# A change to a kernel

A Trainium2 kernel in Tile for eight cores. Each change is traced through the code before it is run; then its result is given, and at the end why.

## The inputs

From the reference program:

~~~python
D_MODEL = 1024
BATCH = 1
SEQ = 2048
DEPTH = 1
SSM_WIDTH = D_MODEL // 2
SSM_GROUP = 16
SSM_GROUPS = SSM_WIDTH // SSM_GROUP
SSM_STATE = 64
SB_HEAD_DIM = 64
SB_WIDTH = D_MODEL // 2
SB_HEADS = SB_WIDTH // SB_HEAD_DIM
MIX_WIDTH = SSM_WIDTH + SB_WIDTH
IN_WIDTH = SSM_WIDTH + 3 * SB_WIDTH
Q_BLOCK = 128
MEM_LEN = 256
XA_HEADS = 4
XA_HEAD_DIM = 128
XA_WIDTH = XA_HEADS * XA_HEAD_DIM
D_FF = 4 * D_MODEL
NORM_EPS = 1e-6
DT_MIN = 1e-3
DT_MAX = 1e-1
kernel_name = "hymba_s5_stickbreaking_block"
~~~

The reference program's inputs, by name, type and shape, before any split over the cores:

~~~text
x: bfloat16 [1, 2048, 1024]
mem: bfloat16 [1, 256, 1024]
g_mix: bfloat16 [1, 1024]
w_in: bfloat16 [1, 1024, 2048]
ssm_a_re: bfloat16 [1, 32, 64]
ssm_a_im: bfloat16 [1, 32, 64]
ssm_log_dt: bfloat16 [1, 32]
ssm_b_re: bfloat16 [1, 32, 64, 16]
ssm_b_im: bfloat16 [1, 32, 64, 16]
ssm_c_re: bfloat16 [1, 32, 16, 64]
ssm_c_im: bfloat16 [1, 32, 16, 64]
ssm_d: bfloat16 [1, 512]
ssm_w_glu: bfloat16 [1, 512, 512]
sb_g_q: bfloat16 [1, 64]
sb_g_k: bfloat16 [1, 64]
g_out_ssm: bfloat16 [1, 512]
g_out_sb: bfloat16 [1, 512]
w_out: bfloat16 [1, 1024, 1024]
g_xa: bfloat16 [1, 1024]
g_mem: bfloat16 [1, 1024]
xa_w_q: bfloat16 [1, 1024, 512]
xa_w_kv: bfloat16 [1, 1024, 1024]
xa_g_q: bfloat16 [1, 128]
xa_g_k: bfloat16 [1, 128]
xa_w_o: bfloat16 [1, 512, 1024]
g_mlp: bfloat16 [1, 1024]
w_up: bfloat16 [1, 1024, 4096]
w_down: bfloat16 [1, 4096, 1024]
~~~

## The kernel

This version passes the check below.

~~~python
import numpy as np
import ml_dtypes
import concourse.bass as bass
from concourse import mybir
F32 = mybir.dt.float32
F16 = mybir.dt.float16
BF16 = mybir.dt.bfloat16
AF = mybir.ActivationFunctionType
OP = mybir.AluOpType
AX = mybir.AxisListType
P = 128
R = 8
GROUPS = [list(range(8))]
EPS = 1e-6
BSCALE = 32.0
MAGIC = 12582912.0
NRING = 19
TWO_PI = 6.283185307179586
def input_shard_spec():
    eight = ("core_a", "core_b", "hbm")
    return {
        "ssm_a_re": (None, eight, None),
        "ssm_a_im": (None, eight, None),
        "ssm_log_dt": (None, eight),
        "ssm_b_re": (None, eight, None, None),
        "ssm_b_im": (None, eight, None, None),
        "ssm_c_re": (None, eight, None, None),
        "ssm_c_im": (None, eight, None, None),
        "ssm_d": (None, eight),
    }
def bc(ap, n):
    return ap.unsqueeze(2).broadcast_to([ap.shape[0], ap.shape[1], n])
def kernel(tc, ins, outs):
    nc = tc.nc
    out = outs[0]
    V, A, G, T, S = nc.vector, nc.scalar, nc.gpsimd, nc.tensor, nc.sync
    pid = S.partition_id()
    from contextlib import ExitStack
    es = ExitStack()
    with es:
        sb = es.enter_context(tc.tile_pool(name="sb", bufs=1))
        wk = es.enter_context(tc.tile_pool(name="wk", bufs=2))
        ps = es.enter_context(tc.tile_pool(name="ps", bufs=2, space=bass.MemoryType.PSUM))
        es.enter_context(tc.manual_schedule())
        def big(name):
            return ps.tile([P, 2, 512], F32, name=name, tag="big", bufs=2)
        def ring(name):
            return sb.tile([P, 4096], BF16, name=name, tag="ring", bufs=NRING)
        def k2(name, shape=(P, 1024), dt=F16):
            return wk.tile(list(shape), dt, name=name, tag="k2", bufs=3)
        def k1(name, shape=(P, 512), dt=F16):
            return wk.tile(list(shape), dt, name=name, tag="k1", bufs=2)
        def bank(name, tag="s", dt=F32):
            return ps.tile([P, 512 if dt == F32 else 1024], dt, name=name, tag=tag, bufs=2)
        eye = np.eye(P)
        jj, kk = np.meshgrid(np.arange(P), np.arange(P), indexing="ij")
        c16 = eye.astype(np.float16).view(ml_dtypes.bfloat16)
        cbf = np.concatenate(
            [(jj >= kk) * 1.0, (jj < kk) * 1.0, np.where(jj >= kk, -1e30, 0.0)], axis=1
        ).astype(ml_dtypes.bfloat16)
        NP_ = 17
        NPH = NP_ + 256
        ks = np.concatenate([np.arange(9), np.arange(7, -1, -1), np.arange(256) * 8.0]).astype(np.float32)
        kc_d = nc.inline_tensor(np.concatenate([c16, cbf], axis=1), "kc")
        kidx_d = nc.inline_tensor(np.tile(ks, (P, 1)), "kidx")
        x_sb = [sb.tile([P, 1024], BF16, name=f"x{t}") for t in range(2)]
        for t in range(2):
            S.dma_start(x_sb[t][:], ins["x"][0, bass.ds(pid * P + 1024 * t, P), :])
        kc = sb.tile([P, 4 * P], BF16, name="kc")
        small = sb.tile([P, 2048], BF16, name="small", tag="y2")
        npos = [0]
        def tiny(rows, dt=BF16):
            npos[0] += P
            v = small[0:rows, npos[0] - P:npos[0]]
            return v if dt == BF16 else v.bitcast(dt)
        s5 = sb.tile([P, 2048], F32, name="s5", tag="x2t")
        pos = [0]
        def carve(shape, dt=F32):
            n = int(np.prod(shape))
            w = n if dt == F32 else (n + 1) // 2
            v = s5[:, pos[0]:pos[0] + w]
            pos[0] += w
            if dt != F32:
                v = v.bitcast(dt)[:, 0:n]
            if len(shape) == 2:
                v = v.rearrange("p (a b) -> p a b", a=shape[0])
            elif len(shape) == 3:
                v = v.rearrange("p (a b c) -> p a b c", a=shape[0], b=shape[1])
            return v
        gm, gst, gqs = tiny(8), tiny(26), tiny(2)
        ast, dsk, gso = tiny(8), tiny(1), tiny(8)
        kidx = carve([NPH])
        ldt = carve([4], BF16)
        b_sb = carve([2, 4, 16], BF16)
        cst = carve([P], BF16)[0:64]
        A.dma_start(kc[:], kc_d[:, :])
        A.dma_start(gm, ins["g_mix"][0, :].rearrange("(k p) -> k p", p=P))
        for i, nm in enumerate(("sb_g_q", "sb_g_k")):
            A.dma_start(gqs[i:i + 1, :].rearrange("g (h p) -> g h p", h=2),
                        ins[nm][0:1, :].unsqueeze(1).broadcast_to([1, 2, 64]))
        for i, nm in enumerate(("ssm_b_re", "ssm_b_im")):
            A.dma_start(b_sb[0:64, i], ins[nm][0].rearrange("g p c -> p g c"))
        mhalf = sb.tile([P, 16], F32, name="mhalf")
        G.memset(mhalf[:], -0.5)
        G.dma_start(ldt, ins["ssm_log_dt"][0:1, :].broadcast_to([P, 4]))
        for i, nm in enumerate(("ssm_a_re", "ssm_a_im")):
            G.dma_start(ast[4 * i:4 * i + 4, :].rearrange("g (h p) -> g h p", h=2),
                        ins[nm][0].unsqueeze(1).broadcast_to([4, 2, 64]))
        G.dma_start(kidx, kidx_d[:, :])
        for i, nm in enumerate(("ssm_c_re", "ssm_c_im")):
            G.dma_start(cst[:, 64 * i:64 * i + 64], ins[nm][0].rearrange("g c p -> (g c) p"))
        G.dma_start(dsk.rearrange("o (h p) -> o h p", h=2), ins["ssm_d"][0:1, :].unsqueeze(1).broadcast_to([1, 2, 64]))
        ident = kc[:, 0:P].bitcast(F16)
        triA, triB, negm = (kc[:, i * P:(i + 1) * P] for i in range(1, 4))
        w_in = {}
        win_v = ins["w_in"][0].rearrange("(k p) (j n) -> j p k n", p=P, n=512)
        ORDER = (1, 2, 3, 0)
        for j in ORDER:
            w_in[j] = ring(f"w_in{j}")[:].rearrange("p (k n) -> p k n", k=8)
            S.dma_start(w_in[j], win_v[j])
        S.dma_start(gst[24:25, :], ins["xa_g_q"][:, :])
        S.dma_start(gst[25:26, :], ins["xa_g_k"][:, :])
        for n, nm in enumerate(("g_xa", "g_mem", "g_mlp")):
            S.dma_start(gst[8 * n:8 * n + 8, :], ins[nm][0, :].rearrange("(k p) -> k p", p=P))
        pnt = ring("pnt")[:].bitcast(F16).rearrange("p (t h a d) -> p t h a d", t=2, h=8, a=4)
        send1 = ring("send1")[:].bitcast(F16).rearrange("p (r t a i) -> p r t a i", r=8, t=2, a=2)
        memt = sb.tile([P, 2, 1024], BF16, name="memt", tag="yT")
        S.dma_start(memt[:], ins["mem"][0].rearrange("(t p) d -> p t d", p=P))
        wkv_d = ins["xa_w_kv"][0].rearrange("(k p) (c n) -> c p k n", p=P, c=2)
        wkv = []
        for c in range(2):
            wkv.append(ring(f"wkv{c}")[:].rearrange("p (k n) -> p k n", k=8))
            S.dma_start(wkv[c], wkv_d[c])
        sxr = ring("sxr")
        tab = ring("tab")[:].bitcast(F32).rearrange("p (a g c) -> p a g c", a=2, g=4)
        misc = ring("misc")
        spb = [ring(f"sp{i}")[:].rearrange("p (u n) -> p u n", u=8) for i in range(4)]
        mg = sb.tile([P, 4096], BF16, name="mg", tag="mg")
        S.dma_start(gso[:, 0:64], ins["g_out_ssm"][0, :].rearrange("(k p) -> k p", p=64))
        S.dma_start(gso[:, 64:128], ins["g_out_sb"][0, :].rearrange("(k p) -> k p", p=64))
        wglu = mg[0:64, :].rearrange("p (r n) -> p r n", r=8)
        S.dma_start(wglu, ins["ssm_w_glu"][0].rearrange("(r p) n -> p r n", p=64))
        wo = []
        for c in range(2):
            wo.append(ring(f"wo{c}")[:].rearrange("p (r n) -> p r n", r=8))
            S.dma_start(wo[c][0:64], ins["w_out"][0, 0:512, c * 512:(c + 1) * 512].rearrange("(r p) n -> p r n", p=64))
            S.dma_start(wo[c][64:128], ins["w_out"][0, 512:1024, c * 512:(c + 1) * 512].rearrange("(r p) n -> p r n", p=64))
        wq = ring("wq")[:].rearrange("p (k n) -> p k n", k=8)
        S.dma_start(wq, ins["xa_w_q"][0].rearrange("(k p) n -> p k n", p=P))
        wxo = ring("wxo")[:].rearrange("p (h n) -> p h n", h=4)
        S.dma_start(wxo, ins["xa_w_o"][0].rearrange("(k p) n -> p k n", p=P))
        wup_d = ins["w_up"][0].rearrange("(k p) (b n) -> b p k n", p=P, n=512)
        wdn_d = ins["w_down"][0].rearrange("(b f p) n -> b p f n", p=P, f=4)
        def rpow(dst, src, scale, n):
            V.tensor_scalar(dst, src, scale, EPS, OP.mult, OP.add)
            G.tensor_tensor(dst, dst, mhalf[0:dst.shape[0], 0:n], OP.pow)
        def sumsq(xt, h, ss, on_act):
            if on_act:
                A.activation(h, xt, AF.Square, accum_out=ss)
            else:
                V.tensor_tensor_reduce(h, xt, xt, 1.0, 0.0, OP.mult, OP.add, ss)
        def norm_T(xt, name, gains, dst, on_act, tag="s"):
            h = k2("h")
            ss = wk.tile([P, 1], F32, name="ss", tag="ss", bufs=2)
            sumsq(xt, h[:], ss[:], on_act)
            rs = wk.tile([P, 1], F32, name="rs", tag="rs", bufs=2)
            rpow(rs[:], ss[:], 1.0 / 1024, 1)
            V.tensor_scalar(h[:], xt, rs[:], None, OP.mult)
            yield
            pt = ps.tile([P, 1024], F16, name="pt_" + name, tag=tag, bufs=2)
            for k in range(8):
                T.transpose(pt[:, k * P:(k + 1) * P], h[:, k * P:(k + 1) * P], ident)
            V.tensor_tensor(dst, pt[:].rearrange("p (k t) -> p k t", k=8), bc(gains, P), OP.mult)
            yield
        def run(*gens):
            gens = list(gens)
            while gens:
                for g_ in list(gens):
                    try:
                        next(g_)
                    except StopIteration:
                        gens.remove(g_)
        def take(g_, n):
            for _ in range(n):
                try:
                    next(g_)
                except StopIteration:
                    return
        def run2(main, n, other):
            for _ in other:
                take(main, n)
            for _ in main:
                pass
        def chain(*gens):
            for g_ in gens:
                yield from g_
        gm16 = tiny(8, F16)
        V.tensor_copy(gm16, gm)
        ptg0 = bank("ptg0", dt=F16, tag="o")
        T.transpose(ptg0[:, 0:8], gm16, ident[0:8, 0:8])
        gmT = sb.tile([P, 8], F32, name="gmT")
        V.tensor_copy(gmT[:], ptg0[:, 0:8])
        hT = [sb.tile([P, 8, P], F16, name=f"hT{t}", tag=f"hT{t}") for t in range(2)]
        run(*[norm_T(x_sb[t][:], f"a{t}", gmT[:], hT[t][:], t == 0) for t in range(2)])
        af = k1("af", (8, P), F32)[:]
        V.tensor_copy(af, ast)
        i32 = carve([8])[0:8]
        V.tensor_copy(i32, ident[0:8, 0:8])
        pta = bank("pta", tag="o")
        T.transpose(pta[:, 0:8], af, i32)
        lam = carve([2, 4])
        V.tensor_copy(lam, pta[:, 0:8].rearrange("p (a g) -> p a g", a=2))
        dt_ = carve([4])
        A.activation(dt_, ldt, AF.Exp)
        ld = carve([2, 4])
        V.tensor_tensor(ld[:, 0], lam[:, 0], dt_, OP.mult)
        V.tensor_tensor(ld[:, 1], lam[:, 1], dt_, OP.mult)
        V.tensor_scalar(ld[:, 1], ld[:, 1], 1.0 / TWO_PI, None, OP.mult)
        rd = carve([4])
        V.tensor_scalar(rd, ld[:, 1], MAGIC, MAGIC, OP.add, OP.subtract)
        V.tensor_tensor(ld[:, 1], ld[:, 1], rd, OP.subtract)
        mag = carve([4, NP_])
        for g in range(4):
            V.tensor_scalar(mag[:, g], kidx[:, 0:NP_], ld[:, 0, g:g + 1], None, OP.mult)
        A.activation(mag, mag, AF.Exp)
        sxf = sxr[:].bitcast(F32)
        pf = sxf[:, 0:1024].rearrange("p (g c) -> p g c", g=4)
        pr_ = sxf[:, 1024:2048].rearrange("p (g c) -> p g c", g=4)
        sfr = k1("sfr", (P, 2, 4, NP_), F32)
        sf, sr = sfr[:, 0], sfr[:, 1]
        ssc = carve([2, 4 * NP_]).rearrange("p a (g k) -> p a g k", g=4)
        for f_, r_, o, n, ts, tc_ in ((sf, sr, 0, NP_, ssc[:, 0], ssc[:, 1]), (pf, pr_, NP_, 256, tab[:, 0], tab[:, 1])):
            for g in range(4):
                V.tensor_scalar(f_[:, g], kidx[:, o:o + n], ld[:, 1, g:g + 1], None, OP.mult)
            V.tensor_scalar(r_, f_, MAGIC, MAGIC, OP.add, OP.subtract)
            V.tensor_tensor(f_, f_, r_, OP.subtract)
            A.activation(ts, f_, AF.Sin, scale=TWO_PI * (1 - 1e-7))
            A.activation(tc_, f_, AF.Sin, scale=TWO_PI / 2)
            G.tensor_tensor(tc_, tc_, tc_, OP.mult)
            G.tensor_scalar(tc_, tc_, -2.0, 1.0, OP.mult, OP.add)
        sinr, cosr = tab[:, 0], tab[:, 1]
        ap_ = carve([2, 4 * NP_]).rearrange("p a (g k) -> p a g k", g=4)
        V.tensor_tensor(ap_[:, 0], mag, ssc[:, 1], OP.mult)
        V.tensor_tensor(ap_[:, 1], mag, ssc[:, 0], OP.mult)
        gq16 = tiny(2, F16)
        V.tensor_copy(gq16, gqs)
        ptq0 = bank("ptq0", dt=F16, tag="o")
        T.transpose(ptq0[:, 0:2], gq16, ident[0:2, 0:2])
        gqk = sb.tile([P, 2], F32, name="gqk")
        V.tensor_copy(gqk[:], ptq0[:, 0:2])
        V.tensor_tensor(gqk[:, 0:1], gqk[:, 0:1], gqk[:, 1:2], OP.mult)
        V.tensor_scalar(gqk[:, 0:1], gqk[:, 0:1], 64 ** -0.5, None, OP.mult)
        SLOT = {1: 0, 2: 2, 3: 3, 0: 1}
        def send_blocks(ab):
            for t in range(2):
                pt = bank("ptx", dt=F16)
                for h in range(8):
                    T.transpose(pt[:, h * P:(h + 1) * P],
                                pnt[:, t, h, 2 * ab:2 * ab + 2, :].rearrange("p a d -> p (a d)"), ident)
                pv = pt[:].rearrange("p (h t) -> p h t", h=8)
                if ab == 1:
                    V.tensor_scalar(send1[0:64, :, t, 1], pv[0:64], gqk[0:64, 0:1], None, OP.mult)
                    A.copy(send1[64:128, :, t, 1], pv[64:128])
                else:
                    A.copy(send1[0:64, :, t, 0], pv[0:64])
                    V.tensor_copy(send1[64:128, :, t, 0, :].rearrange("p h (s c) -> p h c s", s=8),
                                  pv[64:128].rearrange("p h (c s) -> p h c s", s=8))
        for j in ORDER:
            pj = big(f"pj{j}")
            for t in range(2):
                for k in range(8):
                    T.matmul(pj[:, t], lhsT=hT[t][:, k], rhs=w_in[j][:, k], start=(k == 0), stop=(k == 7))
            src = pj[:].rearrange("p t (h d) -> p t h d", h=8)
            dst = pnt[:, :, :, SLOT[j], :]
            if j in (1, 2):
                s8 = wk.tile([P, 16], F32, name="s8", tag="s8", bufs=2)
                for t in range(2):
                    sq = k2("sq", (P, 8, 64), F32)
                    A.activation(sq[:], src[:, t], AF.Square)
                    V.tensor_reduce(s8[:, 8 * t:8 * t + 8], sq[:], AX.X, OP.add)
                rpow(s8[:], s8[:], 1.0 / 64, 16)
                for t in range(2):
                    V.tensor_tensor(dst[:, t], src[:, t], bc(s8[:, 8 * t:8 * t + 8], 64), OP.mult)
            else:
                A.copy(dst[:, 0], src[:, 0])
                V.tensor_copy(dst[:, 1], src[:, 1])
            if j == 3:
                send_blocks(1)
        send_blocks(0)
        r1 = sb.tile([P, R, 2, 2, P], F16, name="r1", tag="r1")
        with tc.collective(replica_groups=GROUPS, shared_outs=[r1[:]], sems=1) as cc:
            (recv,) = cc.sems
            inc = cc.remote_dma_broadcast_einops(
                r1[:].rearrange("p r t a i -> p r (t a i)"),
                send1[:].rearrange("p r t a i -> p r (t a i)"),
                remote_sem=recv, rearrange="R p S f -> S p R f")
            cc.wait_inc(recv, inc, acquire=[r1[:]])
        g16 = tiny(26, F16)
        V.tensor_copy(g16, gst)
        ptg = bank("ptg", dt=F16, tag="o")
        T.transpose(ptg[:, 0:26], g16, ident[0:26, 0:26])
        gT = sb.tile([P, 26], F32, name="gT")
        V.tensor_copy(gT[:], ptg[:, 0:26])
        V.tensor_tensor(gqk[:, 1:2], gT[:, 24:25], gT[:, 25:26], OP.mult)
        V.tensor_scalar(gqk[:, 1:2], gqk[:, 1:2], 128 ** -0.5, None, OP.mult)
        sm = carve([6, 4])
        V.tensor_scalar(sm[:, 0], ap_[:, 0, :, 1], -1.0, None, OP.add)
        ai1 = ap_[:, 1, :, 1]
        V.tensor_tensor(sm[:, 1], lam[:, 0], lam[:, 0], OP.mult)
        V.tensor_tensor(sm[:, 2], lam[:, 1], lam[:, 1], OP.mult)
        V.tensor_tensor(sm[:, 1], sm[:, 1], sm[:, 2], OP.add)
        V.reciprocal(sm[:, 1], sm[:, 1])
        V.tensor_scalar(sm[:, 1], sm[:, 1], BSCALE, None, OP.mult)
        V.tensor_tensor(sm[:, 2], sm[:, 0], lam[:, 0], OP.mult)
        V.tensor_tensor(sm[:, 3], ai1, lam[:, 1], OP.mult)
        V.tensor_tensor(sm[:, 2], sm[:, 2], sm[:, 3], OP.add)
        V.tensor_tensor(sm[:, 4], sm[:, 2], sm[:, 1], OP.mult)
        V.tensor_tensor(sm[:, 2], ai1, lam[:, 0], OP.mult)
        V.tensor_tensor(sm[:, 3], sm[:, 0], lam[:, 1], OP.mult)
        V.tensor_tensor(sm[:, 2], sm[:, 2], sm[:, 3], OP.subtract)
        V.tensor_tensor(sm[:, 5], sm[:, 2], sm[:, 1], OP.mult)
        V.tensor_copy(b_sb[64:128], b_sb[0:64])
        bb, bA = carve([2, 4, 16]), carve([2, 4, 16])
        t4 = carve([4, 16])
        V.tensor_tensor(bb[:, 0], b_sb[:, 0], bc(sm[:, 4], 16), OP.mult)
        V.tensor_tensor(t4, b_sb[:, 1], bc(sm[:, 5], 16), OP.mult)
        V.tensor_tensor(bb[:, 0], bb[:, 0], t4, OP.subtract)
        V.tensor_tensor(bb[:, 1], b_sb[:, 1], bc(sm[:, 4], 16), OP.mult)
        V.tensor_tensor(t4, b_sb[:, 0], bc(sm[:, 5], 16), OP.mult)
        V.tensor_tensor(bb[:, 1], bb[:, 1], t4, OP.add)
        V.tensor_copy(bA[0:64, 0], bb[0:64, 0])
        V.tensor_scalar(bA[0:64, 1], bb[0:64, 1], -1.0, None, OP.mult)
        V.tensor_copy(bA[64:128, 0], bb[64:128, 1])
        V.tensor_copy(bA[64:128, 1], bb[64:128, 0])
        BAz = sxr[:, 0:2048].bitcast(F16).rearrange("p (g s n) -> p g s n", g=4, s=8)
        V.memset(BAz, 0.0)
        u1, u2 = (sxf[:, 1024 + 512 * i:1536 + 512 * i].rearrange("p (g s c) -> p g s c", g=4, s=8) for i in range(2))
        def pw(a, i, lo, n):
            return ap_[:, i, :, lo:lo + n].unsqueeze(3).broadcast_to([P, 4, n, 16])
        def rep(v, n):
            return v.unsqueeze(2).broadcast_to([P, 4, n, 16])
        V.tensor_tensor(u1, rep(bA[:, 0], 8), pw(ap_, 0, 9, 8), OP.mult)
        V.tensor_tensor(u2, rep(bA[:, 1], 8), pw(ap_, 1, 9, 8), OP.mult)
        for g in range(4):
            V.tensor_tensor(BAz[:, g, :, 16 * g:16 * g + 16], u1[:, g], u2[:, g], OP.add)
        Min = mg[:].bitcast(F16).rearrange("p (g s n) -> p g s n", g=4, s=8)
        for g in range(4):
            ptm = bank("ptm", dt=F16)
            for s in range(8):
                T.transpose(ptm[64:128, s * P:(s + 1) * P], BAz[:, g, s], ident)
            A.copy(Min[64:128, g], ptm[64:128].rearrange("p (s n) -> p s n", s=8))
        go16 = tiny(8, F16)
        V.tensor_copy(go16, gso)
        ptg3 = bank("ptg3", dt=F16, tag="o")
        T.transpose(ptg3[:, 0:8], go16, ident[0:8, 0:8])
        goT = sb.tile([P, 8], F32, name="goT")
        V.tensor_scalar(goT[0:64], ptg3[0:64, 0:8], 0.5, None, OP.mult)
        V.tensor_copy(goT[64:128], ptg3[64:128, 0:8])
        c16t = carve([2, P], F16)[0:64]
        V.tensor_copy(c16t[:, 0, 0:64], cst[:, 0:64])
        V.tensor_scalar(c16t[:, 0, 64:128], cst[:, 64:128], -1.0, None, OP.mult)
        V.tensor_scalar(c16t[:, 1, 0:64], cst[:, 64:128], -1.0, None, OP.mult)
        V.tensor_scalar(c16t[:, 1, 64:128], cst[:, 0:64], -1.0, None, OP.mult)
        ptc = bank("ptc", dt=F16, tag="o")
        for i in range(2):
            T.transpose(ptc[:, i * 64:(i + 1) * 64], c16t[:, i], ident[0:64, 0:64])
        cA = bb
        V.tensor_scalar(cA, ptc[:, 0:128].rearrange("p (i g c) -> p i g c", i=2, g=4),
                        1.0 / BSCALE, None, OP.mult)
        CA = k1("CA", (P, 4, 8, 16))[:]
        CAz = misc[:, 0:2048].bitcast(F16).rearrange("p (g s n) -> p g s n", g=4, s=8)
        G.memset(CAz, 0.0)
        V.tensor_tensor(u1, rep(cA[:, 0], 8), pw(ap_, 0, 1, 8), OP.mult)
        V.tensor_tensor(u2, rep(cA[:, 1], 8), pw(ap_, 1, 1, 8), OP.mult)
        for g in range(4):
            V.tensor_tensor(CAz[:, g, :, 16 * g:16 * g + 16], u1[:, g], u2[:, g], OP.add)
        V.tensor_tensor(CA[:, :, 0, :], cA[:, 0], bc(ap_[:, 0, :, 0], 16), OP.mult)
        V.tensor_tensor(t4, cA[:, 1], bc(ap_[:, 1, :, 0], 16), OP.mult)
        V.tensor_tensor(CA[:, :, 0, :], CA[:, :, 0, :], t4, OP.add)
        V.tensor_tensor(CA[:, :, 1:8, :], u1[:, :, 0:7], u2[:, :, 0:7], OP.add)
        Bz = k1("Bz", (P, 4, P))[:]
        V.memset(Bz, 0.0)
        for g in range(4):
            V.tensor_copy(Bz[:, g, 64 + 16 * g:80 + 16 * g], BAz[:, g, 7, 16 * g:16 * g + 16])
        pK = ps.tile([P, 8, 64], F32, name="pK", tag="s", bufs=2)
        for g in range(4):
            T.matmul(pK[:, :, 16 * g:16 * g + 16], lhsT=Bz[:, g], rhs=CA[:, g], start=True, stop=True)
        Kt = carve([8, 64], F16)
        d16 = tiny(1, F16)
        V.tensor_copy(d16, dsk)
        ptd = bank("ptd", dt=F16, tag="o")
        T.transpose(ptd[:, 0:1], d16, ident[0:1, 0:1])
        dT = carve([1])
        V.tensor_copy(dT, ptd[:, 0:1])
        V.tensor_copy(Kt[64:128, 1:8], pK[64:128, 1:8])
        V.scalar_tensor_tensor(Kt[64:128, 0], ident[64:128, 64:128], dT[64:128], pK[64:128, 0], OP.mult, OP.add)
        memT = [sb.tile([P, 8, P], F16, name=f"memT{t}", tag=f"hT{t}") for t in range(2)]
        run(*[norm_T(memt[:, t], f"m{t}", gT[:, 8:16], memT[t][:], True) for t in range(2)])
        kxT = sb.tile([P, 4, 256], F16, name="kxT")
        vx = sb.tile([P, 2, 512], F16, name="vx")
        for t in range(2):
            pk = big(f"pkv{t}")
            for c in range(2):
                for k in range(8):
                    T.matmul(pk[:, c], lhsT=memT[t][:, k], rhs=wkv[c][:, k], start=(k == 0), stop=(k == 7))
            A.copy(vx[:, t], pk[:, 1])
            src = pk[:, 0].rearrange("p (h d) -> p h d", h=4)
            sq = k2("sqk", (P, 4, P), F32)
            A.activation(sq[:], src, AF.Square)
            s8 = wk.tile([P, 4], F32, name="s4", tag="s4", bufs=2)
            V.tensor_reduce(s8[:], sq[:], AX.X, OP.add)
            rpow(s8[:], s8[:], 1.0 / 128, 4)
            kn = k1("kn", (P, 4, P))
            V.tensor_tensor(kn[:], src, bc(s8[:], P), OP.mult)
            pt = bank("ptk", dt=F16)
            for h in range(4):
                T.transpose(pt[:, h * P:(h + 1) * P], kn[:, h], ident)
            V.tensor_scalar(kxT[:, :, t * P:(t + 1) * P], pt[:, 0:512].rearrange("p (h m) -> p h m", h=4),
                            gqk[:, 1:2], None, OP.mult)
        wup, wdn = [], []
        for b in range(8):
            wup.append(ring(f"wup{b}")[:].rearrange("p (k n) -> p k n", k=8))
            S.dma_start(wup[b], wup_d[b])
        vT = r1[64:128, :, :, 1, :]
        def kblk(b):
            return r1[0:64, b % 8, b // 8, 1, :]
        def qblk(c, lo):
            r0 = (4 * c) % 8
            return r1[0:64, r0 + lo:r0 + 4, c // 2, 0, :]
        def spu(c, kb, n=1):
            u = (0, 4, 12, 24)[c] + kb
            u %= 32
            if n == 1:
                return spb[u // 8][:, u % 8]
            return spb[u // 8][:, u % 8:u % 8 + n]
        def soft(c):
            for i in (3, 2, 1, 0):
                kb = 4 * c + i
                pz = big("pz")
                w = 512 - P * i
                T.matmul(pz[:, 0, P * i:512], lhsT=kblk(kb), rhs=qblk(c, i), start=True, stop=True)
                T.matmul(pz[:, 0, P * i:P * i + P], lhsT=ident, rhs=negm, start=False, stop=True,
                         skip_group_check=True)
                A.activation(spu(c, kb)[:, P * i:512], pz[:, 0, P * i:512], AF.Softplus)
                yield
            for kb in range(4 * c - 1, -1, -2):
                pz = big("pz")
                for e in range(2):
                    T.matmul(pz[:, e], lhsT=kblk(kb - 1 + e), rhs=qblk(c, 0), start=True, stop=True)
                A.activation(spu(c, kb - 1, 2), pz[:], AF.Softplus)
                yield
        dvn = misc[:, 3072:4096].bitcast(F16).rearrange("p (b d) -> p b d", b=16)
        def attend(pair):
            st = {}
            for c in pair:
                st[c] = (bank(f"pS{c}"), bank(f"po{c}", tag="o"))
            for step in range(4 * pair[1] + 4):
                for c in pair:
                    sl = step - 4 * (pair[1] - c)
                    kb = 4 * c + 3 - sl
                    if sl < 0:
                        continue
                    pS, po = st[c]
                    lo = max(0, kb - 4 * c) * P
                    T.matmul(pS[:, lo:512], lhsT=triA, rhs=spu(c, kb)[:, lo:512],
                             start=(sl == 0), stop=True, skip_group_check=True)
                    pr = wk.tile([P, 512], F16, name="pr", tag="pr", bufs=2)
                    A.activation(pr[:, lo:512], pS[:, lo:512], AF.Exp, scale=-1.0)
                    if kb >= 4 * c:
                        V.tensor_tensor(pr[:, lo:lo + P], pr[:, lo:lo + P], triB, OP.mult)
                    if kb > 0:
                        T.matmul(pS[:, lo:512], lhsT=triB, rhs=spu(c, kb)[:, lo:512],
                                 start=False, stop=True, skip_group_check=True)
                    T.matmul(po[64:128, lo:512], lhsT=dvn[:, kb], rhs=pr[:, lo:512],
                             start=(sl == 0), stop=True, skip_group_check=True)
                    yield
            for c in pair:
                t, r0 = c // 2, (4 * c) % 8
                pov = st[c][1][64:128, :].rearrange("p (r i) -> p r i", r=4)
                dst = yT[64:128, r0:r0 + 4, t, :]
                V.tensor_tensor(dst[:, :, 1:P], pov[:, :, 1:P], vT[:, r0:r0 + 4, t, 0:P - 1], OP.add)
                if r0:
                    V.tensor_tensor(dst[:, :, 0], pov[:, :, 0], vT[:, r0 - 1:r0 + 3, t, P - 1], OP.add)
                else:
                    V.tensor_tensor(dst[:, 1:4, 0], pov[:, 1:4, 0], vT[:, 0:3, t, P - 1], OP.add)
                    if t == 0:
                        V.tensor_copy(dst[:, 0:1, 0], pov[:, 0:1, 0])
                    else:
                        V.tensor_tensor(dst[:, 0:1, 0], pov[:, 0:1, 0], vT[:, 7:8, 0, P - 1], OP.add)
                yield
        run(soft(0))
        X = sxf.rearrange("p (a g c) -> p a g c", a=2, g=4)
        Xr, X2 = X[:, 0], X[:, 1]
        def uT(s):
            return r1[64:128, :, :, 0, s * 16:(s + 1) * 16].rearrange("p r t c -> p t r c")
        px = big("px")
        pxv = px[:].rearrange("p a (b c) -> p (a b) c", b=2)
        for g in range(4):
            for s in range(8):
                T.matmul(pxv[:, g].rearrange("p (t r c) -> p t r c", t=2, r=8), lhsT=Min[64:128, g, s], rhs=uT(s),
                         start=(s == 0), stop=(s == 7))
        V.tensor_tensor(Xr, pxv, cosr, OP.mult)
        V.tensor_tensor(X2[0:64], pxv[64:128], sinr[64:128], OP.mult)
        V.tensor_tensor(X2[64:128], pxv[0:64], sinr[0:64], OP.mult)
        V.tensor_tensor(Xr[0:64], Xr[0:64], X2[0:64], OP.add)
        V.tensor_tensor(Xr[64:128], Xr[64:128], X2[64:128], OP.subtract)
        for g in range(4):
            V.tensor_tensor_scan(Xr[:, g], mag[:, g, 8:9].broadcast_to([P, 256]), Xr[:, g], 0.0, OP.mult, OP.add)
        Sp = misc[:, 2048:3072].bitcast(F16).rearrange("p (g c) -> p g c", g=4)
        V.memset(Sp[:, :, 0:1], 0.0)
        V.tensor_tensor(X2[0:64], Xr[64:128], sinr[64:128], OP.mult)
        V.tensor_tensor(X2[64:128], Xr[0:64], sinr[0:64], OP.mult)
        V.tensor_tensor(Xr, Xr, cosr, OP.mult)
        V.tensor_tensor(Sp[0:64, :, 1:256], Xr[0:64, :, 0:255], X2[0:64, :, 0:255], OP.subtract)
        V.tensor_tensor(Sp[64:128, :, 1:256], Xr[64:128, :, 0:255], X2[64:128, :, 0:255], OP.add)
        dvT = sb.tile([P, 2048], F16, name="dvT", tag="y2")
        dv = dvT[64:128, :].rearrange("p (t r i) -> p t r i", t=2, r=8)
        for t in range(2):
            V.tensor_tensor(dv[:, t, :, 1:P], vT[:, :, t, 0:P - 1], vT[:, :, t, 1:P], OP.subtract)
            V.tensor_tensor(dv[:, t, 1:8, 0], vT[:, 0:7, t, P - 1], vT[:, 1:8, t, 0], OP.subtract)
        V.tensor_scalar(dv[:, 0, 0:1, 0], vT[:, 0:1, 0, 0], -1.0, None, OP.mult)
        V.tensor_tensor(dv[:, 1, 0:1, 0], vT[:, 7:8, 0, P - 1], vT[:, 0:1, 1, 0], OP.subtract)
        run(soft(1), soft(2))
        ptv = bank("ptv", dt=F16)
        for b in range(16):
            T.transpose(ptv[:, b * 64:(b + 1) * 64], dvT[64:128, b * P:(b + 1) * P], ident[64:128, 64:128])
        V.tensor_copy(dvn, ptv[:].rearrange("p (b d) -> p b d", b=16))
        yT = sb.tile([P, R, 2, P], F16, name="yT", tag="yT")
        for q in range(2):
            py = big(f"py{q}")
            pyv = py[:].rearrange("p a (b c) -> p (a b) c", b=2)
            for s4 in range(4):
                sp_ = q * 4 + s4
                pyo = pyv[0:64, s4].rearrange("p (t r c) -> p t r c", t=2, r=8)
                for s in range(sp_ + 1):
                    T.matmul(pyo, lhsT=Kt[64:128, sp_ - s], rhs=uT(s), start=(s == 0), stop=False)
                for g in range(4):
                    T.matmul(pyv[0:64, s4], lhsT=CAz[:, g, sp_], rhs=Sp[:, g], start=False, stop=(g == 3))
            A.activation(
                yT[0:64].rearrange("p r t (c s) -> p s t r c", s=8)[:, q * 4:q * 4 + 4],
                pyv[0:64].rearrange("p s (t r c) -> p s t r c", t=2, r=8), AF.Gelu_apprx_tanh) if False else [
                A.activation(
                    yT[0:64].rearrange("p r t (c s) -> p t r c s", s=8)[:, :, :, :, q * 4 + s4],
                    pyv[0:64, s4].rearrange("p (t r c) -> p t r c", t=2, r=8), AF.Gelu_apprx_tanh)
                for s4 in range(4)]
        y2 = sb.tile([P, R, 2, P], F16, name="y2", tag="y2")
        def exchange(dst, src):
            with tc.collective(replica_groups=GROUPS, shared_outs=[dst], sems=1) as cc:
                (recv,) = cc.sems
                inc = cc.remote_dma_broadcast_einops(dst, src, remote_sem=recv, rearrange="R p S f -> S p R f")
                cc.wait_inc(recv, inc, acquire=[dst])
        exchange(y2[0:64].rearrange("p r t i -> p r (t i)"), yT[0:64].rearrange("p r t i -> p r (t i)"))
        run(attend((0, 1)))
        exchange(y2[64:128, :, 0, :], yT[64:128, :, 0, :])
        ones = sb.tile([P, 2], F16, name="ones")
        V.memset(ones[:], 1.0)
        x2t = sb.tile([P, 2, 1024], F32, name="x2t", tag="x2t")
        x2 = [x2t[:, t] for t in range(2)]
        rr = sb.tile([P, 2, 2], F32, name="rr")
        def mixer_half(t, hf, yv, add_to, tag):
            lo = 64 * hf
            ysq, yw = k2("ysq", (P, 8, P)), k2("yw", (P, 8, P))
            V.tensor_tensor(yw[lo:lo + 64], yv, bc(goT[lo:lo + 64, :], P), OP.mult)
            V.tensor_tensor(ysq[lo:lo + 64], yv, yv, OP.mult)
            yield
            pa = big("pa")
            for c in range(2):
                for r in range(R):
                    T.matmul(pa[:, c], lhsT=yw[lo:lo + 64, r], rhs=wo[c][lo:lo + 64, r],
                             start=(r == 0), stop=(r == R - 1))
                if c == 0:
                    yield
            pst = big("pst") if tag == "big" else bank("pst", tag=tag)
            pv = pst[:, 0, 0:1] if tag == "big" else pst[:, 0:1]
            for r in range(R):
                T.matmul(pv, lhsT=ysq[lo:lo + 64, r], rhs=ones[lo:lo + 64, 0:1], start=(r == 0), stop=(r == R - 1))
            rc = rr[:, t, hf:hf + 1]
            rpow(rc, pv, (1.0 / 2048, 1.0 / 512)[hf], 1)
            V.scalar_tensor_tensor(x2[t], pa[:].rearrange("p a n -> p (a n)"), rc, add_to, OP.mult, OP.add)
            yield
        def glu(t):
            pg = bank(f"pg{t}")
            for r in range(R):
                T.matmul(pg[:], lhsT=y2[0:64, r, t], rhs=wglu[:, r], start=(r == 0), stop=(r == R - 1))
            th = k1("th")
            A.activation(th[:], pg[:], AF.Tanh, scale=0.5)
            yield
            pt = bank("ptg", dt=F16)
            for r in range(R):
                T.transpose(pt[0:64, r * P:(r + 1) * P], th[:, r * 64:(r + 1) * 64], ident)
            V.scalar_tensor_tensor(y2[0:64, :, t], pt[0:64].rearrange("p (r t) -> p r t", r=8), 1.0,
                                   y2[0:64, :, t], OP.add, OP.mult)
            yield
        run(glu(0), glu(1))
        run(chain(mixer_half(0, 0, y2[0:64, :, 0], x_sb[0][:], "s"), mixer_half(1, 0, y2[0:64, :, 1], x_sb[1][:], "s")),
            soft(3))
        def xattn(t, act_ok):
            h2T = sb.tile([P, 8, P], F16, name=f"h2T{t}", tag=f"hT{t}")
            yield from norm_T(x2[t], f"x{t}", gT[:, 0:8], h2T[:], act_ok, tag="big")
            pqb = big("pq")
            pq = pqb[:, 0]
            for k in range(8):
                T.matmul(pq, lhsT=h2T[:, k], rhs=wq[:, k], start=(k == 0), stop=(k == 7))
            src = pq.rearrange("p (h d) -> p h d", h=4)
            sq = k2("sqq", (P, 4, P), F32)
            A.activation(sq[:], src, AF.Square)
            s8 = wk.tile([P, 4], F32, name="s4q", tag="s4", bufs=2)
            V.tensor_reduce(s8[:], sq[:], AX.X, OP.add)
            rpow(s8[:], s8[:], 1.0 / 128, 4)
            qn = k1("qn", (P, 4, P))
            V.tensor_tensor(qn[:], src, bc(s8[:], P), OP.mult)
            yield
            pt = ps.tile([P, 1024], F16, name="ptq", tag="big", bufs=2)
            for h in range(4):
                T.transpose(pt[:, h * P:(h + 1) * P], qn[:, h], ident)
            qxT = k1("qxT", (P, 4, P))
            V.tensor_copy(qxT[:], pt[:, 0:512].rearrange("p (h m) -> p h m", h=4))
            yield
            psc = big("psc")
            scv = psc[:].rearrange("p a (b m) -> p (a b) m", b=2)
            for h in range(4):
                T.matmul(scv[:, h], lhsT=qxT[:, h], rhs=kxT[:, h], start=True, stop=True)
            mx = wk.tile([P, 4], F32, name="mx", tag="mx", bufs=2)
            V.tensor_reduce(mx[:], scv, AX.X, OP.max, negate=True)
            pe = k2("pe", (P, 4, 256))
            sm4 = wk.tile([P, 4], F32, name="sm4", tag="sm4", bufs=2)
            for h in range(4):
                A.activation(pe[:, h], scv[:, h], AF.Exp, bias=mx[:, h:h + 1], accum_out=sm4[:, h:h + 1])
                if h == 1:
                    yield
            V.reciprocal(sm4[:], sm4[:])
            for h in range(4):
                V.tensor_scalar(pe[:, h], pe[:, h], sm4[:, h:h + 1], None, OP.mult)
            yield
            pt = ps.tile([P, 1024], F16, name="ptp", tag="big", bufs=2)
            for h in range(4):
                for m in range(2):
                    T.transpose(pt[:, (2 * h + m) * P:(2 * h + m + 1) * P], pe[:, h, m * P:(m + 1) * P], ident)
            pT = k2("pT", (P, 8, P))
            V.tensor_copy(pT[:], pt[:].rearrange("p (a m) -> p a m", a=8))
            yield
            potb = big("pot")
            pot = potb[:, 0]
            for h in range(4):
                for m in range(2):
                    T.matmul(pot[:, h * P:(h + 1) * P], lhsT=vx[:, m, h * P:(h + 1) * P], rhs=pT[:, 2 * h + m],
                             start=(m == 0), stop=(m == 1))
            oT = k1("oT", (P, 4, P))
            V.tensor_copy(oT[:], pot.rearrange("p (h t) -> p h t", h=4))
            yield
            px3 = big("px3")
            for c in range(2):
                for h in range(4):
                    T.matmul(px3[:, c], lhsT=oT[:, h], rhs=wxo[:, h, c * 512:(c + 1) * 512],
                             start=(h == 0), stop=(h == 3))
            V.tensor_tensor(x2[t], px3[:].rearrange("p a n -> p (a n)"), x2[t], OP.add)
            yield
        act = {}
        def mlp_norm(t, act_ok):
            h3T = sb.tile([P, 8, P], F16, name=f"h3T{t}", tag=f"hT{t}")
            act[t] = (sb.tile([P, 32, P], BF16, name=f"act{t}", tag=("r1", "mg")[t]), h3T)
            yield from norm_T(x2[t], f"f{t}", gT[:, 16:24], h3T[:], act_ok, tag="big")
        def mlp_up(t, act_ok):
            a, h3T = act[t]
            for fq in range(8):
                pu = ps.tile([P, 4, P], F32, name="pu", tag="o", bufs=2)
                for e in range(4):
                    for k in range(8):
                        T.matmul(pu[:, e], lhsT=wup[fq][:, k, e * P:(e + 1) * P], rhs=h3T[:, k],
                                 start=(k == 0), stop=(k == 7))
                rl = k1("rl", (P, 4, P))
                if act_ok:
                    A.activation(rl[:], pu[:], AF.Relu)
                else:
                    V.tensor_scalar(rl[:], pu[:], 0.0, None, OP.max)
                V.tensor_tensor(a[:, 4 * fq:4 * fq + 4], rl[:], rl[:], OP.mult)
                yield
        gat = []
        def mlp_down(t):
            a, _ = act[t]
            for c in range(2):
                pd = bank(f"pd{t}{c}")
                for f in range(32):
                    T.matmul(pd[:], lhsT=a[:, f], rhs=wdn[f // 4][:, f % 4, c * 512:(c + 1) * 512],
                             start=(f == 0), stop=(f == 31))
                    if f % 8 == 7:
                        yield
                of = wk.tile([P, 512], BF16, name="of", tag="pr", bufs=2)
                V.tensor_tensor(of[:], pd[:], x2[t][:, c * 512:(c + 1) * 512], OP.add)
                g_ = ring(f"gat{t}{c}")[:].rearrange("p (r n) -> p r n", r=8)
                with tc.collective(replica_groups=GROUPS, shared_outs=[g_], sems=1) as cc:
                    (recv,) = cc.sems
                    inc = cc.remote_dma_broadcast_einops(g_, of[:], remote_sem=recv, repeat="R p f -> S p R f")
                    cc.wait_inc(recv, inc, acquire=[g_])
                S.dma_start(out[0, 1024 * t:1024 * t + 1024, c * 512:(c + 1) * 512].rearrange("(r p) n -> p r n", r=R), g_)
                yield
        for b in range(3):
            wdn.append(ring(f"wdn{b}")[:].rearrange("p (f n) -> p f n", f=4))
            S.dma_start(wdn[b], wdn_d[b])
        cA0 = chain(mixer_half(0, 1, y2[64:128, :, 0], x2[0], "big"), xattn(0, False))
        at = attend((2, 3))
        take(at, 4)
        run2(at, 2, cA0)
        exchange(y2[64:128, :, 1, :], yT[64:128, :, 1, :])
        for b in range(3, 7):
            wdn.append(ring(f"wdn{b}")[:].rearrange("p (f n) -> p f n", f=4))
            S.dma_start(wdn[b], wdn_d[b])
        run(mlp_norm(0, True))
        run(chain(mixer_half(1, 1, y2[64:128, :, 1], x2[1], "s"), xattn(1, True), mlp_norm(1, True)), mlp_up(0, True))
        wdn.append(ring("wdn7")[:].rearrange("p (f n) -> p f n", f=4))
        S.dma_start(wdn[7], wdn_d[7])
        run(mlp_down(0))
        run(mlp_up(1, True))
        run(mlp_down(1))
~~~

## The check

Each version is built for the chip and then run in the instruction-level simulator with its race detector on. The run must end, and the outputs must be finite and agree with the reference within bounds. A version can fail by a data race, a semaphore race, a deadlock, NaN or inf, wrong values, a read of memory that it has not written, or a refusal by the build. The simulator fills memory that was never written with NaN and refuses most reads of bytes that still belong to an earlier tile. Tile gives a tile its slot at its first write; tiles of one tag take their slots in the order in which the code first writes them, while other ready work may be reordered; a deadlock over slots is found when the kernel is built.

## Change 1, to the kernel above

~~~diff
--- before.py
+++ after.py
@@ -4,6 +4,7 @@
 from concourse import mybir
 F32 = mybir.dt.float32
 F16 = mybir.dt.float16
+I32 = mybir.dt.int32
 BF16 = mybir.dt.bfloat16
 AF = mybir.ActivationFunctionType
 OP = mybir.AluOpType
@@ -100,8 +101,6 @@
                         ins[nm][0:1, :].unsqueeze(1).broadcast_to([1, 2, 64]))
         for i, nm in enumerate(("ssm_b_re", "ssm_b_im")):
             A.dma_start(b_sb[0:64, i], ins[nm][0].rearrange("g p c -> p g c"))
-        mhalf = sb.tile([P, 16], F32, name="mhalf")
-        G.memset(mhalf[:], -0.5)
         G.dma_start(ldt, ins["ssm_log_dt"][0:1, :].broadcast_to([P, 4]))
         for i, nm in enumerate(("ssm_a_re", "ssm_a_im")):
             G.dma_start(ast[4 * i:4 * i + 4, :].rearrange("g (h p) -> g h p", h=2),
@@ -152,8 +151,14 @@
         wup_d = ins["w_up"][0].rearrange("(k p) (b n) -> b p k n", p=P, n=512)
         wdn_d = ins["w_down"][0].rearrange("(b f p) n -> b p f n", p=P, f=4)
         def rpow(dst, src, scale, n):
-            V.tensor_scalar(dst, src, scale, EPS, OP.mult, OP.add)
-            G.tensor_tensor(dst, dst, mhalf[0:dst.shape[0], 0:n], OP.pow)
+            ms, t_ = (wk.tile([P, 16], F32, name=nm, tag=nm, bufs=2) for nm in ("nms", "nt"))
+            ms, t_ = ms[:, 0:n], t_[:, 0:n]
+            V.tensor_scalar(ms, src, scale, EPS, OP.mult, OP.add)
+            V.tensor_scalar(dst.bitcast(I32), ms.bitcast(I32), -0.5, 1597463007.0, OP.mult, OP.add)
+            for _ in range(3):
+                V.scalar_tensor_tensor(t_, dst, -0.5, dst, OP.mult, OP.mult)
+                V.tensor_tensor(t_, t_, ms, OP.mult)
+                V.scalar_tensor_tensor(dst, t_, 1.5, dst, OP.add, OP.mult)
         def sumsq(xt, h, ss, on_act):
             if on_act:
                 A.activation(h, xt, AF.Square, accum_out=ss)
~~~

### Trace

1. The diff, hunk by hunk.
- `I32 = mybir.dt.int32` is a new module name.
- `mhalf` (`[P, 16]` F32, pool `sb`) and its `G.memset` are removed.
- `rpow` is rewritten. The GpSimd `OP.pow` goes. Two `wk` tiles under the new tags `nms` and `nt`, `bufs=2` each, come in, with one integer-view seed and three Newton rounds on VectorE.
- No PSUM tag, collective or ring changes.

2. Is any reader of `mhalf` left? Its only read was `mhalf[0:dst.shape[0], 0:n]` inside the old `rpow`, which is gone. The removed memset sat between DMA issues on `G`, and none of those reads its bytes. The removed pow took a V to G to V handoff with it; its replacement writes `dst` on V. Consumers of `dst` are V instructions: `V.tensor_scalar(h[:], xt, rs[:], ...)`, `V.tensor_tensor(dst[:, t], src[:, t], bc(s8...))`, `kn`, `qn`, and the `scalar_tensor_tensor` with `rc`. The Trainium skill's VectorE page warns that the pipeline drain does not make a same-engine read-after-write safe: a `[P,1]` statistic read as the next op's scalar comes back stale. That is the shape of `rs` here. Tile generates the semaphores for dependencies on its tiles, and every operand here is a tile view, outside any critical section, so these edges are covered.

3. Shapes at each call.
- `norm_T`: `dst = rs[:]`, `src = ss[:]`, both `[128,1]`, `n = 1`.
- Projection: `s8[:]`, `[128,16]`, in place, `n = 16`; this equals the full `[P,16]` temporaries.
- Memory keys and queries: `[128,4]`, in place, `n = 4`.
- `mixer_half`: `dst = rr[:, t, hf:hf+1]`, `[128,1]`; `src = pv`, `[128,1]` in PSUM.

Every `dst` has 128 partitions, so `ms[:, 0:n]` and `t_[:, 0:n]` match. For the in-place calls `ms` takes the source before the seed line overwrites `dst`.

4. Operand legality. The first instruction has one tensor input, at times in PSUM, and writes SBUF fp32. The rest have SBUF operands only, all starting at partition 0, so the two-input forms never start in different quadrants. The `bitcast(I32)` goes from 4 bytes to 4 bytes, so strides and alignment hold. Both immediates are floats with arithmetic ops; fp32 immediates are what the engine takes whatever the tensor dtype.

5. Does int32 arithmetic in fp32 break the seed? The skill says integer operands are converted and are exact only below 2^24. Take `ms = 1.0`: bits 1065353216. Times -0.5 gives -532676608, plus 1597463007 gives 1064786399. In fp32 between 2^29 and 2^30 the spacing is 64, so rounding costs some tens of units in the last place of the seed, about 4e-6 relative. The immediate itself is rounded to a multiple of 128, which is equally small. The result is below 2^31, so the int32 write does not overflow. As a float, 1064786399 is about 0.966: the usual seed, within about 3.5 percent.

6. Are signs and operand order right in the Newton rounds? `V.scalar_tensor_tensor(Kt..., ident..., dT..., pK..., OP.mult, OP.add)` shows the convention: (in0 op0 scalar) op1 in1. So `t_ = (dst * -0.5) * dst`, then `t_ * ms`, then `dst = (t_ + 1.5) * dst`. That is y(1.5 - 0.5·m·y²). For m = 1, y = 0.966: t = -0.46658, y becomes 0.966 × 1.03342 = 0.99828. The next round is off by about 4e-6, and the third lands at fp32 rounding. A relative error e becomes about 1.5e², so 0.035, 1.8e-3, 5e-6, rounding. This agrees with `pow(-0.5)`.

7. Could `ms` be zero, negative or unwritten? Each source is a sum of squares and `EPS` is added, so `ms >= 1e-6`; the bits are positive. For m = 1e-6, y² is about 1e6, with no overflow. `ms` is written over `0:n` before its read, `t_` is written first in each round, and the unused columns of the 16 are never read. The seed line writes all of `dst` before `dst` is read.

8. Slots of `nms` and `nt`. Two slots each, one new tile of each per call, all accesses on V, and no `yield` within `rpow`, so interleaved generators cannot nest two half-finished calls. The third call reuses slot 0 after call one's last V access, which comes earlier in V's program. No wait points forward, so there is no cycle of slots.

9. Space, since `NRING = 19` is large. Bytes per partition, each slot padded to 32:
- ring 19×8192 = 155648; `x0`, `x1` 4096; `kc` 1024; tag `y2` 4096; `x2t` 8192; `yT` 4096; `mg` 8192; `r1` 8192; `hT0`, `hT1` 4096: 197632.
- `kxT` 2048, `vx` 2048: 201728.
- `k2` 3×2048, `k1` 2×1024, `pr` 2×1024: 211968.
- `gmT` 32, `gqk` 32, `gT` 128, `goT` 32, `ones` 32, `rr` 32: 288, giving 212256.
- `ss` 64, `rs` 64, `s8` 128, `s4` 64, `mx` 64, `sm4` 64: 448, giving 212704.

With `mhalf` (64) the old sum is 212768. The new one drops 64 and adds 2×2×64 = 256: 212960. Against 208 KiB = 212992, 32 bytes remain. The sum fits, though the skill gives that limit only approximately, and any reservation the printed lines do not show is unknown.

10. PSUM read in `mixer_half`: `V.tensor_scalar(ms, src, ...)` is the single read of `pv`, on the same engine and at the same place as the removed line's read. The Newton rounds never return to PSUM, so bank use is unchanged. GpSimd still runs its `tc_` work, whose operands `rpow` does not share.

11. Weighing. The arithmetic converges, the shapes match and the ordering rests on tile dependencies. The riskiest new access is the int32 write of `dst`, closed by the value staying near 1e9 and by the three rounds. The main remaining doubt is the 32-byte space margin, which would show as a build refusal. The forecast is a pass.

Verdict before the run: it passes the check (chance of passing: 80 in 100).

### Result

The version was refused by the build.

~~~text
ValueError: Not enough space for pool "wk" with 10.6875 kb per partition, max_allocated=0 in MemoryType.SB. There was 10.5625 kb per partition left
Pool allocated at kernel.py:53
~~~

## Trying a fix

The message asks 10.6875 kb (10944 bytes) for pool "wk" and reports 10.5625 kb (10816 bytes) left, so 128 are missing. The first number recounts: `k2` 6144, `k1` 2048, `pr` 2048, `ss`, `rs`, `s4`, `mx` and `sm4` 64 each, `s8` 128, making 10688, plus 256 for `nms` and `nt`. Step 9 has that sum, but its 32 spare bytes take 208 KiB as the limit; the printed remainder is 160 bytes below what that gives. Removing `mhalf` freed 64 bytes, and the two new tags took 256. A repair must return 128. One slot each for `nms` and `nt` does so on the change's own line: both live only within one `rpow` call, which has no `yield`, and are touched by VectorE alone.

~~~diff
--- before.py
+++ after.py
@@ -152,5 +152,5 @@
         wdn_d = ins["w_down"][0].rearrange("(b f p) n -> b p f n", p=P, f=4)
         def rpow(dst, src, scale, n):
-            ms, t_ = (wk.tile([P, 16], F32, name=nm, tag=nm, bufs=2) for nm in ("nms", "nt"))
+            ms, t_ = (wk.tile([P, 16], F32, name=nm, tag=nm, bufs=1) for nm in ("nms", "nt"))
             ms, t_ = ms[:, 0:n], t_[:, 0:n]
             V.tensor_scalar(ms, src, scale, EPS, OP.mult, OP.add)
~~~

The pool now asks 10688 + 128 = 10816 bytes, exactly what is left, so the fit has no margin and rests on an equal size being accepted. Each new `ms` or `t_` waits only for VectorE accesses written earlier, so no slot cycle arises. The integer-view seed has not yet been run and could hide a second fault, though three Newton rounds absorb its rounding. A pass is likely. Chance of passing: 84 in 100.

The patched version passed the check.

The run confirms that one slot each for `nms` and `nt` makes the pool fit with no byte to spare, and that with the integer seed and three Newton rounds the outputs agree with the reference within the bounds of the check; it was not run on a chip. The patch cures the fault and gives up only the second slot of each tag. One slot each for `mx`, `sm4` and `s8` would also return 128 bytes.

## Why change 1 failed

The rule, from the refusal, is that a pool's tags times their buffers, each slot padded, must fit what the earlier pool left. Before the change the same count left `wk` 64 bytes of room, with the one shared constant of the old `rpow` already counted in `sb`. The net growth of 192 used that room up and went past it.

On a chip. The build refuses this version, so no program exists and nothing reaches a chip.

The trace in hindsight. Step 9 went wrong in its last comparison; its sums hold. The false move was "Against 208 KiB = 212992, 32 bytes remain. The sum fits". It took the Trainium skill's approximate usable size (≈208 KiB on the SBUF page) as exact to 32 bytes, though the step itself called it approximate. No printed line shows what takes the 160 bytes between that figure and the one the message implies. Step 2 also misplaces the removed memset: it was the first instruction written on `G`, before its DMA issues and not between them, which has no bearing on the refusal.

What the code did show is the growth: 192 bytes net, in a kernel that the step's own count left 224 bytes short of an approximate figure. Step 11 named the margin as the main doubt, yet forecast a pass at 80. Steps 5, 6 and 7, on the seed and the Newton rounds, hold: the patched version passes with the same arithmetic and shapes, on one slot per tag instead of two.

To carry over. When a change adds tags to a pool of a nearly full kernel, count each tag as padded bytes times `bufs` and set the net growth against the spare room. A margin of a few dozen bytes under an approximate limit is no evidence of a fit.
